# A change to a kernel

A Trainium2 kernel in Tile. Each change is traced through the code before it is run; then its result is given, and at the end why.

## The inputs

From the reference program:

~~~python
D_MODEL = 1024
BATCH = 1
SEQ = 256
DEPTH = 2
D_MIX = D_MODEL
SB_WIDTH = D_MIX // 2
CONV_WIDTH = D_MIX - SB_WIDTH
SB_HEAD_DIM = 64
SB_HEADS = SB_WIDTH // SB_HEAD_DIM
CONV_K = 3
Q_BLOCK = 128
D_FF = 7 * D_MODEL // 2
N_EXPERTS = 8
TOP_K = 2
D_PLE = 256
N_DENSE = (DEPTH + 1) // 2
N_MOE = DEPTH // 2
D_IN_PROJ = 3 * SB_WIDTH + 3 * CONV_WIDTH
EPS = 1e-6
kernel_name = "hybrid_stickbreak_shortconv_moe_ple"
_drawn_inputs = setup_inputs
def setup_inputs(seed: int = 0) -> dict:
    key = jax.random.key(seed)
    ks = jax.random.split(key, 24)
    def nrm(k, shape, scale):
        return jax.random.normal(k, shape, jnp.float32) * scale
    def gain(k, shape):
        return 1.0 + 0.02 * jax.random.normal(k, shape, jnp.float32)
    return {
        "x": nrm(ks[0], (BATCH, SEQ, D_MODEL), 1.0),
        "p": nrm(ks[1], (DEPTH, BATCH, SEQ, D_PLE), 1.0),
        "mix_norm_g": gain(ks[2], (DEPTH, D_MODEL)),
        "w_in": nrm(ks[3], (DEPTH, D_MODEL, D_IN_PROJ), D_MODEL ** -0.5),
        "q_norm_g": gain(ks[4], (DEPTH, SB_HEAD_DIM)),
        "k_norm_g": gain(ks[5], (DEPTH, SB_HEAD_DIM)),
        "conv_w": nrm(ks[6], (DEPTH, CONV_K, CONV_WIDTH), CONV_K ** -0.5),
        "conv_b": nrm(ks[7], (DEPTH, CONV_WIDTH), 0.02),
        "attn_out_g": gain(ks[8], (DEPTH, SB_WIDTH)),
        "conv_out_g": gain(ks[9], (DEPTH, CONV_WIDTH)),
        "w_o": nrm(ks[10], (DEPTH, D_MIX, D_MODEL), D_MIX ** -0.5),
        "ffn_norm_g": gain(ks[11], (DEPTH, D_MODEL)),
        "dense_w1": nrm(ks[12], (N_DENSE, D_MODEL, D_FF), D_MODEL ** -0.5),
        "dense_w3": nrm(ks[13], (N_DENSE, D_MODEL, D_FF), D_MODEL ** -0.5),
        "dense_w2": nrm(ks[14], (N_DENSE, D_FF, D_MODEL), D_FF ** -0.5),
        "router_w": nrm(ks[15], (N_MOE, D_MODEL, N_EXPERTS), D_MODEL ** -0.5),
        "moe_w1": nrm(ks[16], (N_MOE, N_EXPERTS, D_MODEL, D_FF), D_MODEL ** -0.5),
        "moe_w3": nrm(ks[17], (N_MOE, N_EXPERTS, D_MODEL, D_FF), D_MODEL ** -0.5),
        "moe_w2": nrm(ks[18], (N_MOE, N_EXPERTS, D_FF, D_MODEL), D_FF ** -0.5),
        "ple_norm_g": gain(ks[19], (DEPTH, D_MODEL)),
        "ple_gate_w": nrm(ks[20], (DEPTH, D_MODEL, D_MODEL), D_MODEL ** -0.5),
        "ple_proj_w": nrm(ks[21], (DEPTH, D_PLE, D_MODEL), D_PLE ** -0.5),
    }
def setup_inputs(seed=0):
    import zlib
    import numpy as np
    out = dict(_drawn_inputs(seed))
    spreads = {}
    factors = {'q_norm_g': 3.925,
     'k_norm_g': 7.594,
     'attn_out_g': 2.98,
     'conv_out_g': 2.71,
     'ple_norm_g': 29.512,
     'ffn_norm_g': 3.111}
    for name, (base, spread) in spreads.items():
        noise = np.random.default_rng([zlib.crc32(name.encode()), seed]).standard_normal(out[name].shape)
        drawn = base * np.exp(spread * noise) if base else spread * noise
        out[name] = __import__('jax').numpy.asarray(drawn.astype(out[name].dtype))
    for name, factor in factors.items():
        out[name] = (out[name] * factor).astype(out[name].dtype)
    return out
~~~

## The kernel

This version passes the check below. Parts that the changes do not touch are left out, as marked.

~~~python
from contextlib import ExitStack
import concourse.bass as bass
import concourse.tile as tile
from concourse import mybir
from concourse._compat import with_exitstack
F32 = mybir.dt.float32
BF16 = mybir.dt.bfloat16
F32R = mybir.dt.float32r
I32 = mybir.dt.int32
AF = mybir.ActivationFunctionType
ALU = mybir.AluOpType
AX = mybir.AxisListType
PSUM = bass.MemoryType.PSUM
P = 128
D = 1024
S = 256
# ... lines 17 to 22 stand in the diff
PART = 1024
NPART = 5
LOADS = (9, 14)
EMB = 2
EPS = 1e-6
G_MIX, G_FFN, G_PLE = 0, 16, 32
G_ATT, G_CONV = 48, 56
# ... lines 30 to 32 left out
NPAR = 164
C_ID, C_LT, C_IOTA, C_E = 0, 128, 256, 384
NCONST = 448
@with_exitstack
def trunk(ctx: ExitStack, tc: tile.TileContext, a, out):
# ... lines 38 to 41 left out
    rawp = pool("rawp", 14)
    wp = pool("wp", NPART)
    xp = pool("xp", 1)
    small = pool("small", 2)
    junkp = pool("junkp", 1)
    acc = pool("acc", 4, space=PSUM)
    mm = pool("mm", 2, space=PSUM)
    tp = pool("tp", 2, space=PSUM)
    tc.keep_in_program_order(nc.scalar.preload_act_table_set("natural_log_exp_and_others"))
    par = const.tile([P, NPAR], F32, name="par")
    nc.sync.dma_start(par, a["par"])
    cst = const.tile([P, NCONST], F32, name="cst")
    ident = cst[:, C_ID:C_ID + P]
    lt = cst[:, C_LT:C_LT + P]
    iota = cst[:, C_IOTA:C_IOTA + P]
    elow = cst[:, C_E:C_E + 64].rearrange("p (e f) -> p e f", f=NE)
    mhalf = const.tile([P, 8], F32, name="mhalf")
# ... lines 59 to 64 stand in the diff
    nc.vector.scalar_tensor_tensor(gqk, par[:, G_Q:G_Q + 2], 0.125, par[:, G_K:G_K + 2],
                                   op0=ALU.mult, op1=ALU.mult)
    h = [state.tile([P, D], F32, name=f"h{t}") for t in range(NT)]
    def load(src, w=2048, n=1):
        raw = rawp.tile([P, w], F32, tag="raw", name="raw")
        for i in range(n):
            cs = slice(i * w // n, (i + 1) * w // n)
            nc.sync.dma_start(raw[:, cs], src[:, cs])
        return raw
    def split(raw, w=PART, pieces=1, eng=nc.vector):
        wh = wp.tile([P, w], F32R, tag="wh", name="wh")
        wl = wp.tile([P, w], F32R, tag="wl", name="wl")
        n = w // pieces
        for i in range(pieces):
            cs = slice(i * n, (i + 1) * n)
            nc.scalar.copy(wh[:, cs], raw[:, cs])
            eng.tensor_sub(wl[:, cs], raw[:, cs], wh[:, cs].bitcast(F32))
        return wh, wl
# ... lines 83 to 85 left out
    for l in range(2):
        plan += [(a["w_in"][l, j, hf], 512 if j < 3 else S) for j in range(6) for hf in range(2)]
        plan += [(a["w_o"][l, n, i], 512) for i in range(2) for n in range(2)]
        for e in range(1 if l == 0 else NE):
            up = [a[n] if l == 0 else a[n][e] for n in (("d_w1", "d_w3") if l == 0 else ("m_w1", "m_w3"))]
            dn = a["d_w2"] if l == 0 else a["m_w2"][e]
            plan += [[(w[b, hf], 512) for w in up for hf in range(2)] + [(dn[b, hf], D) for hf in range(2)]
                     + (emb(l) if (l, e, b) in ((0, 0, NB - 2), (1, NE - 1, EMB - 1)) else [])
                     for b in range(NB)]
        plan += [(a["w_g"][l, n, hf], 512) for n in range(2) for hf in range(2)]
# ... lines 96 to 113 left out
    def loads(upto):
        for i in range(len(ready), min(upto, len(parts))):
            (src, n), c = parts[i]
            if i not in raws:
                w = src.shape[-1]
                raw = load(src, w, 2 if i < 4 else 1)
                for j in range(-(-w // PART)):
                    raws[i + j] = raw[:, j * PART:min(w, (j + 1) * PART)]
    def prepare(upto, eng=nc.vector):
        loads(upto)
        while len(ready) < min(upto, len(parts)):
            i = len(ready)
            n = parts[i][0][1]
            raw = raws.pop(i)
            ready.append([x.rearrange("p (k n) -> p k n", n=n) for x in split(raw, raw.shape[-1], pieces[0], eng)])
    def weights(src=None, n=None, once=False, keep=0):
        if src is not None:
            width = src.shape[-1]
            raw = load(src, width)
# ... lines 133 to 144 left out
        def at(k):
            c = k // kp
            if once and c not in seen:
                seen.add(c)
# ... lines 149 to 152 left out
    def mm3(ps, lh, ll, rh, rl, start, stop):
        nc.tensor.matmul(ps, ll, rh, start=start, stop=False)
        nc.tensor.matmul(ps, lh, rl, start=False, stop=False)
        nc.tensor.matmul(ps, lh, rh, start=False, stop=stop)
    def rstd(dst, ss, n):
        ms = small.tile(list(ss.shape), F32, tag="ms", name="ms")
        nc.vector.tensor_scalar(ms, ss, 1.0 / n, EPS, op0=ALU.mult, op1=ALU.add)
        nc.gpsimd.tensor_tensor(dst, ms, mhalf[:, 0:ss.shape[-1]], op=ALU.pow)
    class TokenRstd:
        def __init__(self, src=None):
            self.src = src or h
            self.ss = small.tile([P, 2, NT], F32, tag="ss", name="ss")
            self.r = None
        def part(self, n):
            for t in range(NT):
                junk = junkp.tile([P, 512], BF16, tag="junk", name="junk")
                nc.scalar.activation(junk, self.src[t][:, n * 512:(n + 1) * 512], AF.Square,
                                     accum_out=self.ss[:, n, t:t + 1])
        def done(self):
            nc.vector.tensor_add(self.ss[:, 0, :], self.ss[:, 0, :], self.ss[:, 1, :])
            self.r = small.tile([P, NT], F32, tag="r", name="r")
            rstd(self.r, self.ss[:, 0, :], D)
    def scaled_split(dh, dl, src, g):
# ... lines 176 to 183 stand in the diff
            self.h, self.l = x_tiles(raw)
            self.rs = TokenRstd(self.src)
        def step(self, k):
            pts = []
            for kk, (pl, tag) in enumerate(((tp, "t"), self.other)):
                pts.append(pl.tile([P, 512], F32, tag=tag, name="pt"))
                for t in range(NT):
                    nc.tensor.transpose(pts[kk][:, t * P:(t + 1) * P],
                                        self.src[t][:, (k + kk) * P:(k + kk + 1) * P], ident)
            for kk in range(2):
                scaled_split(self.h[:, k + kk, :], self.l[:, k + kk, :], pts[kk][:, 0:S],
                             par[:, self.g0 + k + kk:self.g0 + k + kk + 1])
        def rest(self):
            self.step(4)
            self.step(6)
# ... lines 199 to 201 left out
            self.rs.part(0)
            self.rs.part(1)
            self.rs.done()
    def run(chunks, between=()):
        between = dict(between)
        for i, c in enumerate(chunks):
            c()
            for f in between.get(i, ()):
                f()
    def gemm_tokens(xh, xl, k0s, pss, done, srcs=None, first=False, final=False):
        chunks = []
        held = {}
        def chunk(i, t, ks=range(4)):
            if t == 0 and 0 in ks:
                held[i] = weights(*((srcs[i], 512) if srcs is not None else ()))
            if i == 0 and t == 0 and 0 in ks:
                held["ps"] = pss()
            ts = slice(t * P, (t + 1) * P)
            for k in ks:
                kk = k0s[i] + k
                mm3(held["ps"][t], xh[:, kk, ts], xl[:, kk, ts], *held[i](k),
                    start=(i == 0 and k == 0), stop=(i == len(k0s) - 1 and k == 3))
            if i == len(k0s) - 1 and 3 in ks:
                done(t, held["ps"][t])
        def halves(i, t):
            if i == 0:
                held["c"] = [held["ps"][t], *pss(1)]
            for c in range(2):
                cs = slice(c * S, (c + 1) * S)
                ps = held["c"][c][:, 0:S]
                for k in range(4):
                    kk = k0s[i] + k
# ... lines 234 to 251 left out
    def mixer(l, xt, after):
        with tc.tile_pool(name="att", bufs=2) as ap, tc.tile_pool(name="att1", bufs=1) as a1:
            if l == 0:
                xh, xl = x_tiles()
                rs = TokenRstd()
                xsq = rawp.tile([P, KD, S], F32, tag="raw", name="xsq")
                raw = rawp.tile([P, 4, 512], F32, tag="raw", name="raw")
                xr = rawp.tile([P, KD, S], F32, tag="raw", name="xr")
                ready.extend([wp.tile([P, 2, 512], F32R, tag=n, name=n) for n in ("wh", "wl")] for _ in range(2))
# ... lines 261 to 265 left out
                for k in range(KD):
                    scaled_split(xh[:, k, :], xl[:, k, :], xr[:, k, :], par[:, G_MIX + k:G_MIX + k + 1])
                    if k < 4:
                        wh, wl = [x[:, k % 2, :] for x in ready[k // 2]]
# ... lines 270 to 275 left out
            else:
                xh, xl, rs = xt.h, xt.l, xt.rs
            qk = rawp.tile([P, 2, 4, S], F32, tag="raw", name="qk")
# ... lines 279 to 282 left out
                    t = rawp.tile([P, 2, 1024], F32, tag="raw", name="vg")
# ... lines 284 to 286 left out
            qn = rawp.tile([P, 2 * NT, 512], F32, tag="raw", name="qn")
            def tokens_in():
# ... lines 289 to 291 left out
                rs.r = small.tile([P, NT], F32, tag="r", name="r")
# ... lines 293 to 295 left out
                gt = rawp.tile([P, P], F32, tag="raw", name="gt")
# ... lines 297 to 302 left out
            def qkv_done(j):
                def done(t, ps):
                    rt = rs.r[:, t:t + 1]
                    if j == 2:
                        nc.scalar.activation(v_g()[0][:, t, :], ps, AF.Identity, scale=rt)
                        return
                    n = qn[:, j * NT + t, :]
                    nc.scalar.activation(n, ps, AF.Square, scale=rt)
                    s8 = small.tile([P, NH], F32, tag="s8", name="s8")
                    nc.vector.reduce_sum(s8, n.rearrange("p (a d) -> p a d", d=DH), axis=AX.X)
                    r8 = small.tile([P, NH], F32, tag="r8", name="r8")
                    rstd(r8, s8, DH)
                    nc.vector.tensor_scalar(r8, r8, rt, None, op0=ALU.mult)
                    nc.vector.tensor_mul(n.rearrange("p (a d) -> p a d", d=DH),
                                         ps.rearrange("p (a d) -> p a d", d=DH),
                                         r8.rearrange("p (a o) -> p a o", o=1).broadcast_to([P, NH, DH]))
                return done
            def head_T(j, t):
                def go():
                    pt = tp.tile([P, 512], F32, tag="t", name="pt")
# ... lines 323 to 356 left out
                z = acc.tile([P, 512], F32, tag="acc", name="z")
# ... lines 358 to 376 left out
                later = acc.tile([P, 512], F32, tag="acc", name="later")
# ... lines 378 to 401 left out
            def conv_chunk(j, c):
                if c % 2 == 0:
                    held["w"] = weights()
                ps = mm.tile([P, 512], F32, tag="mm", name="pu")
                ms = slice(c % 2 * P, (c % 2 + 1) * P)
                for k in range(KD):
                    wh, wl = held["w"](k)
# ... lines 409 to 467 left out
            def out_done(i, n):
                def done(t, ps):
                    def add():
                        hn = h[t][:, n * 512:(n + 1) * 512]
                        nc.vector.scalar_tensor_tensor(hn, ps, rm[i][:, t:t + 1], hn, op0=ALU.mult, op1=ALU.add)
                    if rm[i] is None:
                        wait.append(add)
                    else:
                        add()
                return done
            part = lambda i, n: gemm_tokens(mh, ml, (i * 4,), banks("po"), out_done(i, n))
# ... lines 479 to 490 left out
    def hidden_T(m, fp):
        pt = tp.tile([P, 512], F32, tag="t", name="pt")
        for c in range(4):
            nc.tensor.transpose(pt[:, c * P:(c + 1) * P], m[:, c * P:(c + 1) * P], ident)
        th = fp.tile([P, 4, P], F32R, tag="th", name="th")
        tl = fp.tile([P, 4, P], F32R, tag="tl", name="tl")
        pv = pt.rearrange("p (c q) -> p c q", q=P)
        nc.scalar.copy(th, pv)
        nc.vector.tensor_sub(tl, pv, th.bitcast(F32))
        return th, tl
    def dense(l, xt, fill, nxt):
        with tc.tile_pool(name="ffn", bufs=4) as fp:
            xh, xl = xt.h, xt.l
            accs = [[None] * 2 for _ in range(NT)]
            def down_part(b, hf, hts, w, n, t):
                if accs[t][n] is None:
                    accs[t][n] = acc.tile([P, 512], F32, tag="acc", name="y")
                th, tl = hts[t]
# ... lines 509 to 519 left out
            for b in range(NB):
# ... lines 521 to 525 left out
                def up_done(t, ps):
                    ms[t] = fp.tile([P, 512], F32, tag="m", name="m", bufs=2)
                    nc.vector.scalar_tensor_tensor(ms[t], ps, xt.rs.r[:, t:t + 1], ss[t],
                                                   op0=ALU.mult, op1=ALU.mult)
                c1 = gemm_tokens(xh, xl, (0, 4), banks("p1", mm, "mm"), gate_done)
                c3 = gemm_tokens(xh, xl, (0, 4), banks("p3", mm, "mm"), up_done)
# ... lines 532 to 534 left out
                elif b == 1:
                    between[0] = [lambda ms=first: prev.extend(hidden_T(ms[t], fp) for t in range(NT))]
                run(c1 + c3, between)
# ... lines 538 to 541 left out
                hts = [hidden_T(ms[0], fp)]
                down(b - 1, 1, prev)
                if b == NB - 1:
                    fill[0]()
                hts.append(hidden_T(ms[1], fp))
# ... lines 547 to 551 left out
            for n in range(2):
                for t in range(NT):
                    for hf in range(2):
                        down_part(NB - 1, hf, prev, w[hf], n, t)
                    if n == 1:
                        if x is None:
                            x = nxt()
                        x.step(t * 2)
                for t in range(NT):
                    hn = h[t][:, n * 512:(n + 1) * 512]
# ... lines 562 to 568 stand in the diff
                self.x[n] = rawp.tile([P, 2, NT, 512], F32R, tag="raw", name="hx")
        def part(self, n, t):
# ... lines 571 to 588 stand in the diff
                                 par[:, G_FFN + l * 8:G_FFN + l * 8 + 8]
                                 .rearrange("p (k o) -> p k o", o=1).broadcast_to([P, KD, NE]))
            self.bits = const.tile([P, 2, P], BF16, tag="bits", name="bits")
            nc.vector.tensor_copy(self.bits[:, 0, :], lt)
            nc.vector.tensor_copy(self.bits[:, 1, :], onesr.bitcast(F32))
        def half(self, n, t):
            pt = tp.tile([P, 4, P], F32, tag="t", name="pt")
            for k in range(4):
                nc.tensor.transpose(pt[:, k, :], h[t][:, (n * 4 + k) * P:(n * 4 + k + 1) * P], ident)
            ts = slice(t * P, (t + 1) * P)
            if t == 0:
                nc.scalar.copy(self.hT[:, n * 4:n * 4 + 4, ts], pt)
            else:
                nc.vector.tensor_copy(self.hT[:, n * 4:n * 4 + 4, ts], pt)
        def step(self, k):
            self.half(0, k // 2)
        def logits(self, n, t):
            for k in range(n * 4, n * 4 + 4):
                nc.tensor.matmul(self.lg[t][:, 0:NE], self.hT[:, k, t * P:(t + 1) * P], self.rg[:, k, :],
                                 start=(k == 0), stop=(k == KD - 1))
        def choose(self, mp, rp):
            self.mp, self.rp = mp, rp
            sh4 = [P, NT, NE, NE]
            lg = rp.tile([P, NT, NE], F32, tag="lg", name="lg")
            nc.scalar.copy(lg[:, 0, :], self.lg[0][:, 0:NE])
            nc.vector.tensor_copy(lg[:, 1, :], self.lg[1][:, 0:NE])
            own = lg.rearrange("p t (e o) -> p t e o", o=1).broadcast_to(sh4)
            oth = lg.rearrange("p t (o f) -> p t o f", o=1).broadcast_to(sh4)
            big = rp.tile(sh4, F32, tag="big", name="big")
            eq = rp.tile(sh4, F32, tag="eq", name="eq")
# ... lines 619 to 624 left out
            rank = rp.tile([P, NT, NE], F32, tag="rank", name="rank")
            nc.vector.reduce_sum(rank, big, axis=AX.X)
            sel = mp.tile([P, NT, NE], F32, tag="sel", name="sel")
            selb = rp.tile([P, NT, NE], BF16, tag="selb", name="selb")
            nc.vector.tensor_single_scalar(selb, rank, 1.5, op=ALU.is_lt)
            nc.vector.tensor_single_scalar(sel, rank, 1.5, op=ALU.is_lt)
            pp = tp.tile([P, 512], F32, tag="t", name="ppos")
            ltb, oneb = self.bits[:, 0, :], self.bits[:, 1, :]
            nc.tensor.matmul(pp[:, 0:8], ltb, selb[:, 0, :], start=True, stop=True)
            nc.tensor.matmul(pp[:, 8:16], ltb, selb[:, 1, :], start=True, stop=False)
            nc.tensor.matmul(pp[:, 8:16], oneb, selb[:, 0, :], start=False, stop=True)
            nc.tensor.matmul(pp[:, 16:24], oneb, selb[:, 0, :], start=True, stop=False)
            nc.tensor.matmul(pp[:, 16:24], oneb, selb[:, 1, :], start=False, stop=True)
            pos = mp.tile([P, NT, NE], F32, tag="pos", name="pos")
            nc.vector.tensor_copy(pos.rearrange("p t e -> p (t e)"), pp[:, 0:16])
            self.sel, self.pos, self.lgs, self.cnts = sel, pos, lg, pp
        def counts(self):
            cmax = self.rp.tile([P, 1], F32, tag="cmax", name="cmax")
# ... lines 643 to 653 stand in the diff
            gate = mp.tile([P, NT, NE], F32, tag="gate", name="gate")
            nc.vector.tensor_sub(gate, lg, bc(top))
            nc.scalar.activation(gate, gate, AF.Exp)
            nc.vector.tensor_mul(gate, gate, self.sel)
            den = rp.tile([P, NT], F32, tag="den", name="den")
            nc.vector.reduce_sum(den, gate, axis=AX.X)
            nc.vector.reciprocal(den, den)
            nc.vector.tensor_mul(gate, gate, bc(den))
            self.gate = gate
# ... lines 663 to 676 stand in the diff
                    pt = pl.tile([P, 512], F32, tag=tag, name="pg")
                pts.append(pt[:, 0:w] if apart else pt[:, kk * S:kk * S + w])
                i = 0
                for t in range(NT):
                    for src in self.parts.block(k + kk, t):
                        nc.tensor.matmul(pts[kk], src,
                                         self.sl[:, t, :, :].rearrange("p i s -> p (i s)"),
                                         start=(i == 0), stop=(i == 2 * NT - 1))
# ... lines 685 to 731 stand in the diff
                    mm3(ys[n], th[:, hf * 2 + c, :], tl[:, hf * 2 + c, :],
                        *[x[:, n * 512:(n + 1) * 512] for x in w(c)],
                        start=(b == 0 and hf == 0 and c == 0), stop=(b == NB - 1 and hf == 1 and c == 1))
        return [lambda: chunk(0), lambda: chunk(1)]
# ... lines 736 to 742 stand in the diff
    def combine(hin, hout, y, slT, gcol, n, pl=tp, tag="t", late=None):
        ns = slice(n * 512, (n + 1) * 512)
        for t in range(NT):
            pc = pl.tile([P, 512], F32, tag=tag, name="pc")
            nc.tensor.matmul(pc, slT[:, t * P:(t + 1) * P], y[1][:, ns], start=True, stop=False)
            nc.tensor.matmul(pc, slT[:, t * P:(t + 1) * P], y[0][:, ns], start=False, stop=True)
            add = (lambda t=t, pc=pc: nc.vector.scalar_tensor_tensor(
                hout[t][:, ns], pc, gcol(t), hin[t][:, ns], op0=ALU.mult, op1=ALU.add))
            if late is None:
                add()
            else:
                late.append(add)
# ... lines 755 to 760 stand in the diff
        def route(self):
            mp, rt = self.mp, self.rt
            n = len(ready)
            rt.logits(0, 0)
            rt.logits(0, 1)
            rt.rs.part(0)
            prepare(n + 1)
            rt.half(1, 0)
# ... lines 769 to 782 stand in the diff
            rt.gates()
            return g
        def main(self, first, fill):
            mp, rt = self.mp, self.rt
            col = lambda e: slice(e, e + 1)
            g = {0: first}
            sT = {}
            ys = {e: [] for e in range(NE)}
            yp = {e: [] for e in range(NE)}
            ht = None
            split = None
            def back(e, n, **where):
# ... lines 795 to 823 stand in the diff
                    if more:
                        if b == 4:
                            g[e // 2 + 1] = self.pair(e // 2 + 1, split)
                        elif b > 4:
                            g[e // 2 + 1].step((b - 5) * 4)
# ... lines 829 to 835 stand in the diff
                            for f in fill:
                                f()
# ... lines 838 to 843 stand in the diff
                for c in range(2):
                    mm3(ys[e][n], ht[0][:, hf * 2 + c, :], ht[1][:, hf * 2 + c, :],
                        *[x[:, n * 512:(n + 1) * 512] for x in w(c)], start=False, stop=(hf == 1 and c == 1))
            w = weights()
            down(w, 0, 0)
            down(w, 0, 1)
            w = weights()
            prepare(used[0] + 1)
            for n in range(2):
                down(w, 1, n)
                y_split(ys[e], yp[e], n)
            prepare(used[0] + 2, nc.gpsimd)
            late = []
            back(e, 0)
            back(e, 1, pl=acc, tag="acc", late=late)
# ... lines 859 to 886 stand in the diff
            if not st:
                st["pp"] = rawp.tile([P, NT, D], F32, tag="raw", name="pp")
                st["p"], st["w"] = [weights(*x) for x in srcs] if srcs else (weights(), weights(keep=1))
            ts = slice(t * P, (t + 1) * P)
            ns = slice(n * 512, (n + 1) * 512)
            ps = mm.tile([P, 512], F32, tag="mm", name="ppp")
            for k in range(2):
                mm3(ps, *[x[:, ts] for x in st["p"](k)], *[x[:, ns] for x in st["w"](k)],
                    start=(k == 0), stop=(k == 1))
            nc.scalar.copy(st["pp"][:, t, ns], ps)
        return [lambda t=t, n=n: go(t, n) for t in range(NT) for n in range(2)], lambda: st["pp"]
    def gated_embedding(l, pp, xt, p2, nxt=None, src=None):
        def done(n):
            def f(t, ps, part=range(2)):
                for c in part:
                    cs = slice(n * 512 + c * S, n * 512 + (c + 1) * S)
                    sg = p2.tile([P, S], F32, tag="sm"[c], name="sg")
                    src_ = ps[c] if isinstance(ps, list) else ps[:, c * S:(c + 1) * S]
                    nc.scalar.activation(sg, src_, AF.Sigmoid, scale=xt.rs.r[:, t:t + 1])
                    nc.vector.tensor_mul(sg, sg, pp()[:, t, cs])
                    if l == 0:
                        nc.vector.tensor_add(h[t][:, cs], h[t][:, cs], sg)
                    else:
                        nc.vector.tensor_add(sg, sg, xt.src[t][:, cs])
                        nc.sync.dma_start(out[t][:, cs], sg)
            return f
        c = []
        for n in range(2):
            c += gemm_tokens(xt.h, xt.l, (0, 4), banks("pgate"), done(n),
# ... lines 916 to 918 left out
        if nxt is not None:
            def make():
                res["x"] = nxt()
                res["x"].step(0)
            between[6] = [make, lambda: res["x"].step(2)]
        run(c, between)
        return res.get("x")
    with tc.manual_schedule(engines={mybir.EngineType.PE}):
        ffn = mixer(0, None, lambda: Transposed(G_FFN, (acc, "acc")))
        prep, pp = embedding()
        xt = dense(0, ffn, prep, lambda: Transposed(G_PLE, raw=True))
# ... lines 930 to 937 stand in the diff
            pieces[0] = 1
            def last(pp, src=None, late=()):
                xt = Transposed(G_PLE + 8, src=moe.out)
                xt.step(0)
                xt.step(2)
                for f in late:
                    f()
                gated_embedding(1, pp, xt, mp, None, src)
            with tc.manual_schedule(engines={mybir.EngineType.Activation, mybir.EngineType.DVE}):
                loads(len(ready) + 2 * LOADS[0])
                late = moe.main(moe.route(), prep)
# ... lines 949 to 955 stand in the diff
                last(pp, a["w_g"][1])
def _layout(inp):
    import numpy as np
    f = {k: np.asarray(v) for k, v in inp.items()}
    c = np.ascontiguousarray
    def rows(w, kb, nb):
# ... lines 962 to 967 left out
    def down(w):
        lead = w.shape[:-2]
        w = w.reshape(*lead, NB, 2, 2, P, D)
        i = len(lead)
        return c(w.transpose(*range(i), i, i + 1, i + 3, i + 2, i + 4).reshape(*lead, NB, 2, P, 2 * D))
# ... lines 973 to 975 left out
    par = np.empty((P, NPAR), np.float32)
    col = lambda g, n: g.reshape(2, n, P).transpose(2, 0, 1).reshape(P, 2 * n)
    par[:, G_MIX:G_MIX + 16] = col(f["mix_norm_g"], 8)
    par[:, G_FFN:G_FFN + 16] = col(f["ffn_norm_g"], 8)
    par[:, G_PLE:G_PLE + 16] = col(f["ple_norm_g"], 8)
    par[:, G_ATT:G_ATT + 8] = col(f["attn_out_g"], 4)
    par[:, G_CONV:G_CONV + 8] = col(f["conv_out_g"], 4)
    par[:, C_W:C_W + 24] = f["conv_w"].reshape(2, 3, 4, P).transpose(3, 0, 1, 2).reshape(P, 24)
    par[:, C_B:C_B + 8] = col(f["conv_b"], 4)
    par[:, G_Q:G_Q + 2] = np.concatenate([f["q_norm_g"], f["q_norm_g"]], 1).T
    par[:, G_K:G_K + 2] = np.concatenate([f["k_norm_g"], f["k_norm_g"]], 1).T
    par[:, ROUTER:ROUTER + 64] = f["router_w"][0].reshape(8, P, NE).transpose(1, 0, 2).reshape(P, 64)
# ... lines 988 to 1025 left out
~~~

## The check

Each version is built for the chip and then run in the instruction-level simulator with its race detector on. The run must end, and the outputs must be finite and agree with the reference within bounds. A version can fail by a data race, a semaphore race, a deadlock, NaN or inf, wrong values, a read of memory that it has not written, or a refusal by the build. The simulator fills memory that was never written with NaN and refuses most reads of bytes that still belong to an earlier tile. Tile gives a tile its slot at its first write; tiles of one tag take their slots in the order in which the code first writes them, while other ready work may be reordered; a deadlock over slots is found when the kernel is built.

## Change 1, to the kernel above

~~~diff
--- before.py
+++ after.py
@@ -17,6 +17,7 @@
 NT = S // P
 KD = D // P
 NE = 8
+CAP = 96
 NH = 8
 DH = 64
 NB = 7
@@ -59,6 +60,7 @@
     nc.vector.memset(mhalf, -0.5)
     gtr = const.tile([P, P], F32R, name="gtr")
     onesr = const.tile([P, P], F32R, name="onesr")
+    late_const = {}
     one1 = const.tile([P, 1], F32, name="one1")
     nc.vector.memset(one1, 1.0)
     gqk = const.tile([P, 2], F32, name="gqk")
@@ -176,8 +178,10 @@
         nc.scalar.activation(dh, src, AF.Identity, scale=g)
         nc.vector.scalar_tensor_tensor(dl, src, g, dh.bitcast(F32), op0=ALU.mult, op1=ALU.subtract)
     def x_tiles(raw=False):
-        return [rawp.tile([P, KD, S], F32R, tag="raw", name=n) if raw else xp.tile([P, KD, S], F32R, tag=n, name=n)
-                for n in ("xh", "xl")]
+        if raw:
+            return [rawp.tile([P, KD, S], F32R, tag="raw", name=n) for n in ("xh", "xl")]
+        x = xp.tile([P, 2, KD, S], F32R, tag="x", name="x")
+        return [x[:, 0], x[:, 1]]
     class Transposed:
         def __init__(self, g0, other=(mm, "mm"), raw=False, src=None):
             self.g0, self.other, self.src = g0, other, src or h
@@ -562,7 +566,8 @@
                     nc.vector.tensor_add(hn, hn, accs[t][n])
             return x
     class Parts:
-        def __init__(self):
+        def __init__(self, r):
+            self.r = r
             self.x = {}
         def half(self, n):
             if n not in self.x:
@@ -571,18 +576,17 @@
             self.half(n)
             hh, hl = self.x[n][:, 0, t, :], self.x[n][:, 1, t, :]
             hn = h[t][:, n * 512:(n + 1) * 512]
-            nc.scalar.copy(hh, hn)
-            nc.vector.tensor_sub(hl, hn, hh.bitcast(F32))
+            scaled_split(hh, hl, hn, self.r()[:, t:t + 1])
         def block(self, k, t):
             return [self.x[k // 4][:, i, t, k % 4 * P:(k % 4 + 1) * P] for i in (1, 0)]
     class Route:
         def __init__(self, l):
             self.l = l
             self.rs = TokenRstd()
-            self.split = Parts()
+            self.split = Parts(lambda: self.r)
             self.split.half(0)
             self.split.half(1)
-            self.hT = xp.tile([P, KD, S], F32, tag="xh", name="hT")
+            self.hT = xp.tile([P, KD, S], F32, tag="x", name="hT")
             self.lg = [mm.tile([P, 512], F32, tag="mm", name="plg") for _ in range(NT)]
             self.rg = const.tile([P, KD, NE], F32, tag="rg", name="rg")
             nc.vector.tensor_mul(self.rg, par[:, ROUTER:ROUTER + 64].rearrange("p (k e) -> p k e", e=NE),
@@ -643,11 +647,13 @@
             nc.vector.reduce_max(cmax, self.cnts[:, 16:24], axis=AX.X)
             self.cnt = self.mp.tile([P, 1], I32, tag="cnt", name="cnt")
             nc.vector.tensor_copy(self.cnt, cmax)
+        def factors(self, mp):
+            self.rs.done()
+            self.r = mp.tile([P, NT], F32, tag="rk", name="rk")
+            nc.vector.tensor_copy(self.r, self.rs.r)
         def gates(self):
-            mp, rp, r, lg = self.mp, self.rp, self.rs.r, self.lgs
+            mp, rp, r, lg = self.mp, self.rp, self.r, self.lgs
             bc = lambda c: c.rearrange("p (t o) -> p t o", o=1).broadcast_to([P, NT, NE])
-            self.r = mp.tile([P, NT], F32, tag="rk", name="rk")
-            nc.vector.tensor_copy(self.r, r)
             nc.vector.tensor_mul(lg, lg, bc(r))
             top = rp.tile([P, NT], F32, tag="top", name="top")
             nc.vector.reduce_max(top, lg, axis=AX.X)
@@ -663,14 +669,20 @@
     class Gather:
         def __init__(self, rt, pos, es, mp, parts, raw):
             self.rt, self.n, self.mp, self.parts = rt, len(es), mp, parts
-            self.sl = mp.tile([P, NT, self.n, P], F32R, tag="sl", name="sl")
+            self.sl = mp.tile([P, NT, self.n, CAP], F32R, tag="sl", name="sl")
             for t in range(NT):
                 for i, e in enumerate(es):
-                    nc.vector.tensor_scalar(self.sl[:, t, i, :], iota, pos[:, t, e], rt.sel[:, t, e],
+                    nc.vector.tensor_scalar(self.sl[:, t, i, :], iota[:, 0:CAP], pos[:, t, e], rt.sel[:, t, e],
                                             op0=ALU.is_equal, op1=ALU.mult)
-            self.h, self.l = x_tiles(raw)
+            if raw:
+                self.halves = [rawp.tile([P, 4, self.n, 2, CAP], F32R, tag="raw", name="xg") for _ in range(2)]
+            else:
+                x = xp.tile([P, 2, 4, self.n, 2, CAP], F32R, tag="x", name="xg")
+                self.halves = [x[:, 0], x[:, 1]]
+        def x(self, k, i):
+            return self.halves[k // 4][:, k % 4, i]
         def step(self, k, pl=tp, tag="t", apart=False):
-            w = self.n * P
+            w = self.n * CAP
             pts = []
             for kk in range(2):
                 if apart or not pts:
@@ -685,47 +697,62 @@
                         i += 1
             for kk in range(2):
                 gc = G_FFN + self.rt.l * 8 + k + kk
-                scaled_split(self.h[:, k + kk, 0:w], self.l[:, k + kk, 0:w], pts[kk],
-                             par[:, gc:gc + 1])
+                x = self.halves[k // 4][:, (k + kk) % 4]
+                scaled_split(x[:, :, 0, :], x[:, :, 1, :],
+                             pts[kk].rearrange("p (i s) -> p i s", s=CAP), par[:, gc:gc + 1])
         def slots(self, i):
             pt = tp.tile([P, 512], F32, tag="t", name="psl")
-            sl = [self.sl[:, t, i, :].bitcast(F32) for t in range(NT)]
             for t in range(NT):
-                nc.tensor.transpose(pt[:, t * P:(t + 1) * P], sl[t], ident)
-            for t in range(NT):
-                nc.tensor.matmul(pt[:, S:S + 1], sl[t], self.rt.r[:, t:t + 1], start=(t == 0), stop=(t == NT - 1))
-            slT = self.mp.tile([P, S], F32R, tag="slT", name="slT")
-            rk = self.mp.tile([P, 1], F32, tag="rslot", name="rslot")
-            nc.scalar.copy(rk, pt[:, S:S + 1])
-            nc.scalar.copy(slT, pt[:, 0:S])
-            return slT, rk
-    def expert_up(ws, b, g, i, rk, fp):
-        ts = slice(i * P, (i + 1) * P)
+                nc.tensor.transpose(pt[0:CAP, t * P:(t + 1) * P], self.sl[:, t, i, :].bitcast(F32), ident)
+            slT = self.mp.tile([CAP, S], F32R, tag="slT", name="slT")
+            nc.scalar.copy(slT, pt[0:CAP, 0:S])
+            return slT
+    def expert_up(ws, b, x, fp):
         st = {}
         def chunk(j, hf):
             if hf == 0:
-                st[j] = mm.tile([P, 512], F32, tag="mm", name="pe")
+                st[j] = [acc.tile([P, 512], F32, tag="acc", name="pe") for _ in range(2)]
             w = weights(ws[j](b, hf), 512) if ws else weights(once=True)
             for k in range(4):
                 kk = hf * 4 + k
-                mm3(st[j], g.h[:, kk, ts], g.l[:, kk, ts], *w(k),
-                    start=(kk == 0), stop=(kk == KD - 1))
+                wh, wl = w(k)
+                xk = x(kk)
+                for q in range(4):
+                    ps = st[j][q // 2]
+                    o = q % 2 * CAP
+                    qs = slice(q * P, (q + 1) * P)
+                    nc.tensor.matmul(ps[:, o:o + CAP], wl[:, qs], xk[:, 0, :], start=(kk == 0 and q % 2 == 0),
+                                     stop=False, skip_group_check=True)
+                    nc.tensor.matmul(ps[:, 0:4 * CAP].rearrange("p (a s) -> p a s", a=2)[:, :, o:o + CAP],
+                                     wh[:, qs], xk, start=False, stop=False, skip_group_check=True)
             if hf == 1:
-                if j == 0:
-                    st["s"] = fp.tile([P, 512], F32, tag="s", name="s")
-                    nc.scalar.activation(st["s"], st[0], AF.Silu, scale=rk())
-                else:
-                    st["m"] = fp.tile([P, 512], F32, tag="m", name="m")
-                    nc.vector.scalar_tensor_tensor(st["m"], st[1], rk(), st["s"], op0=ALU.mult, op1=ALU.mult)
-        return [lambda j=j, hf=hf: chunk(j, hf) for j in range(2) for hf in range(2)], st
+                st["lo", j] = fp.tile([P, 2, 2 * CAP], F32R, tag="lo", name="lo")
+                for i in range(2):
+                    nc.scalar.copy(st["lo", j][:, i, :], st[j][i][:, 2 * CAP:4 * CAP])
+        def fold(j):
+            for i in range(2):
+                nc.tensor.matmul(st[j][i][:, 0:2 * CAP], late_const["identr"], st["lo", j][:, i, :], start=False, stop=True,
+                                 skip_group_check=True)
+            if j == 0:
+                st["s"] = fp.tile([P, 2, 2 * CAP], F32, tag="s", name="s")
+                for i in range(2):
+                    nc.scalar.activation(st["s"][:, i, :], st[0][i][:, 0:2 * CAP], AF.Silu)
+                return
+            m = fp.tile([P, 4, CAP], F32, tag="m", name="m")
+            mf = m.rearrange("p q s -> p (q s)")
+            for i in range(2):
+                nc.vector.tensor_mul(mf[:, i * 2 * CAP:(i + 1) * 2 * CAP], st[1][i][:, 0:2 * CAP], st["s"][:, i, :])
+            th = fp.tile([P, 4, CAP], F32R, tag="th", name="th")
+            tl = fp.tile([P, 4, CAP], F32R, tag="tl", name="tl")
+            nc.scalar.copy(th, m)
+            nc.vector.tensor_sub(tl, m, th.bitcast(F32))
+            st["t"] = (th, tl)
+        return [lambda j=j, hf=hf: chunk(j, hf) for j in range(2) for hf in range(2)], fold, st
     def expert_down(w2, b, ht, ys):
-        st = []
         def chunk(hf):
-            if hf == 0:
-                st.extend(ht())
             if b == 0 and hf == 0:
-                ys.extend(acc.tile([P, 512], F32, tag="acc", name="y") for _ in range(2))
-            th, tl = st
+                ys.extend(mm.tile([P, 512], F32, tag="mm", name="y")[0:CAP, :] for _ in range(2))
+            th, tl = ht
             w = weights(w2(b, hf), D) if w2 else weights(once=True)
             for c in range(2):
                 for n in range(2):
@@ -736,7 +763,7 @@
     def y_split(ys, y, n):
         if not y:
             t = rawp.tile([P, 2, D], F32R, tag="raw", name="y")
-            y.extend((t[:, 0], t[:, 1]))
+            y.extend((t[0:CAP, 0], t[0:CAP, 1]))
         ns = slice(n * 512, (n + 1) * 512)
         nc.scalar.copy(y[0][:, ns], ys[n])
         nc.vector.tensor_sub(y[1][:, ns], ys[n], y[0][:, ns].bitcast(F32))
@@ -755,6 +782,8 @@
     class Moe:
         def __init__(self, rt, m1, mp):
             self.rt, self.m1, self.mp, self.out = rt, m1, mp, None
+            late_const["identr"] = m1.tile([P, P], F32R, tag="identr", name="identr")
+            nc.gpsimd.tensor_copy(late_const["identr"], ident)
         def pair(self, p, parts):
             return Gather(self.rt, self.rt.pos, [slice(e, e + 1) for e in (2 * p, 2 * p + 1)], self.mp,
                           parts, p % 2 == 1)
@@ -769,14 +798,16 @@
             rt.half(1, 1)
             rt.logits(1, 0)
             rt.logits(1, 1)
+            rt.rs.part(1)
+            rt.factors(mp)
+            loads(n + 2 * LOADS[1])
+            rt.split.part(0, 0)
+            rt.split.part(0, 1)
+            rt.choose(mp, self.m1)
+            g = self.pair(0, rt.split)
             rt.split.part(1, 0)
             rt.split.part(1, 1)
-            loads(n + 2 * LOADS[1])
-            rt.choose(self.m1, self.m1)
-            g = self.pair(0, rt.split)
             rt.counts()
-            rt.rs.part(1)
-            rt.rs.done()
             prepare(n + 2)
             for i, k in enumerate(range(0, KD, 2)):
                 g.step(k, *((acc, "acc") if i % 2 else (tp, "t")), apart=True)
@@ -795,29 +826,29 @@
                 if self.out is None:
                     t = rawp.tile([P, NT, D], F32, tag="raw", name="hout")
                     self.out = [t[:, 0], t[:, 1]]
-                combine(self.out if e else h, self.out, yp[e], sT[e][0], lambda t: rt.gate[:, t, col(e)], n, **where)
+                combine(self.out if e else h, self.out, yp[e], sT[e], lambda t: rt.gate[:, t, col(e)], n, **where)
             for e in range(NE):
+                xg = lambda k, e=e: g[e // 2].x(k, e % 2)
                 for b in range(NB):
-                    up, st = expert_up(None, b, g[e // 2], e % 2, lambda: sT[e][1], mp)
+                    up, fold, st = expert_up(None, b, xg, mp)
                     pe_, pb = (e, b - 1) if b else (e - 1, NB - 1)
-                    dn = expert_down(None, pb, lambda: ht, ys[pe_]) if pe_ >= 0 else ()
+                    dn = expert_down(None, pb, ht, ys[pe_]) if pe_ >= 0 else ()
                     up[0]()
                     more = e % 2 == 1 and e < NE - 1
                     if more and b == 4:
-                        split = Parts()
+                        split = Parts(lambda: rt.r)
                         split.part(0, 0)
                         split.part(0, 1)
                     if more and b == 5:
                         split.part(1, 0)
                         split.part(1, 1)
-                    if (e, b) == (0, 1):
-                        ht = hidden_T(ht, mp)
                     if b == 0:
                         sT[e] = g[e // 2].slots(e % 2)
                     up[1]()
                     if b == 1 and e:
                         back(e - 1, 0)
                     up[2]()
+                    fold(0)
                     if b == 1 and e:
                         back(e - 1, 1)
                     up[3]()
@@ -829,7 +860,7 @@
                             g[e // 2 + 1].step((b - 5) * 4 + 2)
                     if dn:
                         dn[0]()
-                    ht = hidden_T(st["m"], mp) if dn else st["m"]
+                    fold(1)
                     if dn:
                         dn[1]()
                         if (e, b) == (NE - 1, EMB):
@@ -838,6 +869,7 @@
                         if pb == NB - 1:
                             y_split(ys[pe_], yp[pe_], 0)
                             y_split(ys[pe_], yp[pe_], 1)
+                    ht = st["t"]
             e = NE - 1
             ahead[0] = 1
             def down(w, hf, n):
@@ -859,28 +891,31 @@
             return late
         def over(self):
             rt, mp = self.rt, self.mp
-            pos2 = self.m1.tile([P, NT, NE], F32, tag="pos2", name="pos2")
-            nc.vector.tensor_single_scalar(pos2, rt.pos, float(-P), op=ALU.add)
-            split = Parts()
+            split = Parts(lambda: rt.r)
             for n in range(2):
                 for t in range(NT):
                     split.part(n, t)
-            with tc.For_i(0, NE, 1) as e:
-                ce = bass.ds(e, 1)
-                g = Gather(rt, pos2, [ce], mp, split, False)
-                for k in range(0, KD, 2):
-                    g.step(k)
-                slT, rk = g.slots(0)
-                ys, y = [], []
-                w = lambda name: (lambda b, hf: a[name][ce, b, hf].rearrange("o p n -> (o p) n"))
-                for b in range(NB):
-                    up, st = expert_up([w("m_w1"), w("m_w3")], b, g, 0, lambda: rk, mp)
-                    run(up)
-                    ht = hidden_T(st["m"], mp)
-                    run(expert_down(w("m_w2"), b, lambda: ht, ys))
-                for n in range(2):
-                    y_split(ys, y, n)
-                    combine(self.out, self.out, y, slT, lambda t: rt.gate[:, t, ce], n)
+            for past in range(CAP, S, CAP):
+                pos2 = self.m1.tile([P, NT, NE], F32, tag="pos2", name="pos2")
+                nc.vector.tensor_single_scalar(pos2, rt.pos, float(-past), op=ALU.add)
+                with tc.For_i(0, NE, 1) as e:
+                    ce = bass.ds(e, 1)
+                    g = Gather(rt, pos2, [ce], mp, split, False)
+                    for k in range(0, KD, 2):
+                        g.step(k)
+                    slT = g.slots(0)
+                    ys, y = [], []
+                    w = lambda name: (lambda b, hf: a[name][ce, b, hf].rearrange("o p n -> (o p) n"))
+                    for b in range(NB):
+                        up, fold, st = expert_up([w("m_w1"), w("m_w3")], b, lambda k: g.x(k, 0), mp)
+                        run(up[0:2])
+                        fold(0)
+                        run(up[2:4])
+                        fold(1)
+                        run(expert_down(w("m_w2"), b, st["t"], ys))
+                    for n in range(2):
+                        y_split(ys, y, n)
+                        combine(self.out, self.out, y, slT, lambda t: rt.gate[:, t, ce], n)
     def embedding(srcs=None):
         st = {}
         def go(t, n):
@@ -930,8 +965,6 @@
         with tc.tile_pool(name="ple2", bufs=2) as p2:
             mix = gated_embedding(0, pp, xt, p2, lambda: Transposed(G_MIX + 8))
         rt = mixer(1, mix, lambda: Route(1))
-        rt.split.part(0, 0)
-        rt.split.part(0, 1)
         with tc.tile_pool(name="moe1", bufs=1) as m1, tc.tile_pool(name="moe2", bufs=2) as mp:
             prep, pp = embedding()
             moe = Moe(rt, m1, mp)
@@ -949,7 +982,7 @@
                 ahead[0] = 3
                 last(pp, late=late)
             n = nc.values_load(rt.cnt[0:1, 0:1], min_val=0, max_val=S)
-            with tc.If(n > P):
+            with tc.If(n > CAP):
                 moe.over()
                 prep, pp = embedding(emb(1))
                 run(prep)
~~~

### Trace

1. Hunks in order.
 - `CAP = 96` and an empty `late_const` dict.
 - `x_tiles`: one `xp` tile, tag `x`, [P,2,KD,S], replaces tags `xh`/`xl`.
 - `Parts(r)`: the halves are now scaled by `rt.r`. `hT` takes tag `x`.
 - `factors` creates `rk` earlier, and `gates` uses it.
 - `Gather`: `sl` has CAP slots; `xg` interleaves h and l; `slots` drops the `rslot` matmul.
 - `expert_up`: output is transposed, in two `acc` banks per j, with `lo` and `fold`.
 - `expert_down`: `ys` moves from `acc` to `mm`, rows 0:CAP.
 - `y_split` takes CAP rows; `Moe` makes `identr`; `route` is reordered; `main` calls the folds; `over` loops past 96 and 192; the two early `split.part` calls go; `n > CAP`.

2. `xp` bytes. `x_tiles` takes 2·8·256·4 = 16384 B, equal to the old `xh`+`xl` at 8192 each. `hT` is 8192 and `xg` is 2·4·2·2·96·4 = 12288, so both fit the slot. The `hT` readers are the logits matmuls, the last being `rt.logits(1, 1)`, which precedes `self.pair(0, rt.split)` and its first `g.step`. Pair 2 writes `x` from e=3, b=5, after experts 0 and 1 last read pair 0. An odd pair takes two raw tiles of 4·2·2·96·4 = 6144 B, within the 8192 B raw slot. The slot order holds.

3. Is `self.r` written before `split.part` reads it? `route` runs `rs.part(1)`, then `factors` (`rs.done()`, copy into `rk`), then `split.part(0, 0)`. `rs.part(0)` stands earlier. Parts halves 0 and 1 are all filled before the first `g.step`. `choose(mp, self.m1)` puts `sel`/`pos` in `mp`, made once. `pp`, held in `tp` until `counts`, meets no other `tp` write in between. Each read has its writer.

4. Do the written-bits work in `expert_up`? For kk=0, q=0: `wl·xh` with start=True covers columns 0:96 and clears the bank's bits. Then `wh` times [xh|xl] writes 0:96 (bits set: add) and 192:288 (bits clear: overwrite). q=1: `wl·xh` goes to 96:192, clear, overwrite; `wh` adds there and overwrites 288:384. q=2 starts the second bank likewise. The Trainium skill's PSUM page gives exactly this rule, one `first_mm` per bank with later disjoint columns overwriting. At kk=7 every column accumulates. No column other than 0:384 is read.

5. `fold`: `lo` holds columns 192:384, and `identr` times `lo` adds to 0:192, giving wl·xh + wh·xh + wh·xl. `identr` comes from a gpsimd copy of SBUF `ident`, legal there. For j=0, Silu fills `s`; for j=1, `tensor_mul` takes one PSUM input and one SBUF input. `m` is [P,4,96] in q order, and `th[:, hf*2+c, :]` is a [128,96] stationary giving 96 output rows, matching `ys[...][0:CAP, :]`. Token scaling formerly through `rk()` is now in `Parts`. The values agree with the old computation.

6. `slots` transposes [128,96] into pt[0:96, 128 columns], and `slT` [96,256] multiplies `y` rows 0:96. Partition ranges agree. In `over`, offsets 96 and 192 with 96 slots cover up to 256 tokens; the pass-specific positions are `pos - past`.

7. `acc` occupancy: four banks. `up[0]` takes two for j=0, `up[2]` two for j=1. `fold(0)` comes after `up[2]` and frees j=0's pair through Silu; `fold(1)` frees j=1's. Next b's `up[0]` needs the first pair, already freed. `back` in the loop uses the default `tp`. No blockage here.

8. `mm` occupancy: `mm = pool("mm", 2, space=PSUM)`, and 4+2+2 fills the eight banks, so two slots. Now `ys.extend(mm.tile([P, 512], F32, tag="mm", name="y")...` takes both for the expert. First write: for expert e, at b=1 (pb=0) in `dn[0]`. Last read: `y_split` when pb is 6. For e=0 to 6 that is at b=0 of e+1, before `ys[e+1]` is written at b=1. So consecutive experts hand over cleanly. Does anything else want tag `mm` in between?

9. Yes: `if (e, b) == (NE - 1, EMB): for f in fill: f()`, with EMB=2 and `fill` being `prep` from `embedding()`. Each `go` does `ps = mm.tile([P, 512], F32, tag="mm", name="ppp")`, then `mm3(ps, ...)`. At e=7, b=2, `dn` serves pb=1. `ys[7]` was first written at b=1, so both `mm` slots hold `y` tiles whose accumulation still has pb=2 to 6 to come.

10. Could those slots be released before `ppp`? The readers of `ys[7]` are the `y_split` calls in the tail `for n in range(2): down(w, 1, n); y_split(...)`. The first runs after `down(w, 1, 0)`, whose matmuls stand after the fill on the tensor queue. PE order is fixed by `with tc.manual_schedule(engines={mybir.EngineType.PE})`, so those matmuls cannot pass the `ppp` matmuls. `ppp` waits for a `y` slot; the `y` slot waits for matmuls behind `ppp`. The cycle is closed on every schedule. Before the change `ys` sat in `acc` and the `mm` tiles were short-lived `pe` banks, so the fill had slots.

11. Remaining places. The tail uses `back(e, 1, pl=acc, tag="acc")` after all up banks are done, and `last` uses `mm` after `y_split`. In `over`, `embedding` runs after the loop, when `ys` is free. SBUF in `mp` per buffer: `s`, `m`, `th`, `tl` and `sl` each drop by 512 B, while `lo` adds 1536, a net saving; `identr` adds 512 B once. Space gives no refusal on the printed lines.

12. Ranking: arithmetic, written-bits, shapes and legality hold where printed. The one fault is the two-slot `mm` tag, held wholly by `ys[7]` while the embedding fill requests a third tile ahead of the matmuls that would free it. It is certain, and the builder's slot allocation should report it as a deadlock before any simulation.

Verdict before the run: it deadlocks (chance of passing: 4 in 100).

### Result

The version deadlocked.

~~~text
DeadlockException: Deadlock detected!
Tile hx_4696 (needed by I-4847, InstActivation from kernel.py::178) is waiting for a slot of tag 'raw' of pool 'rawp' (bufs=14); all of that tag's slots are held by raw_4772, raw_4774, raw_4776, raw_4778, raw_4780, raw_4782, raw_4784, raw_4786, raw_4788, raw_4837, raw_4839, raw_4841, raw_4843, raw_4845.
If the tiles on a line above must be live at the same time, raise bufs= for their tag or give some of them another tag.
  line 1055, in kernel: with tile.TileContext(nc) as tc:
~~~

## Trying a fix

`hx` is a `Parts` half, wanted by the activation in `scaled_split`. The fourteen holders are nine `raw` tiles from `loads(len(ready) + 2 * LOADS[0])` and five from `loads(n + 2 * LOADS[1])`. The change moved all four `rt.split.part` calls behind the second `loads`, so both halves are first written after the pool is full. `prepare(n + 2)`, which splits the first half of the oldest `raw`, stands later in the fixed Activation order. A repair must write both halves before those five loads: nine plus two leaves room for three, and the last two wait for later releases. Moving `loads` after only one half would still block the other.

Steps 9 and 10 name a second slot cycle, `ppp` against `ys[7]` in `mm`; `acc` is idle at that fill, whereas `dense` holds `acc` and keeps `mm`.

~~~diff
--- before.py
+++ after.py
@@ -801,5 +801,4 @@
             rt.rs.part(1)
             rt.factors(mp)
-            loads(n + 2 * LOADS[1])
             rt.split.part(0, 0)
             rt.split.part(0, 1)
@@ -808,4 +807,5 @@
             rt.split.part(1, 0)
             rt.split.part(1, 1)
+            loads(n + 2 * LOADS[1])
             rt.counts()
             prepare(n + 2)
@@ -917,5 +917,5 @@
                         y_split(ys, y, n)
                         combine(self.out, self.out, y, slT, lambda t: rt.gate[:, t, ce], n)
-    def embedding(srcs=None):
+    def embedding(srcs=None, pl=mm, tag="mm"):
         st = {}
         def go(t, n):
@@ -925,5 +925,5 @@
             ts = slice(t * P, (t + 1) * P)
             ns = slice(n * 512, (n + 1) * 512)
-            ps = mm.tile([P, 512], F32, tag="mm", name="ppp")
+            ps = pl.tile([P, 512], F32, tag=tag, name="ppp")
             for k in range(2):
                 mm3(ps, *[x[:, ts] for x in st["p"](k)], *[x[:, ns] for x in st["w"](k)],
@@ -967,5 +967,5 @@
         rt = mixer(1, mix, lambda: Route(1))
         with tc.tile_pool(name="moe1", bufs=1) as m1, tc.tile_pool(name="moe2", bufs=2) as mp:
-            prep, pp = embedding()
+            prep, pp = embedding(pl=acc, tag="acc")
             moe = Moe(rt, m1, mp)
             pieces[0] = 1
~~~

Both `hx` halves now take slots ten and eleven, and the waiting loads depend only on `prepare` and the gather. At the fill both folds have read all four `acc` banks, so `ppp` finds slots, and its copies free them before the next `up[0]`. The `dense` and `over` fills keep `mm`. The remaining risk is a third fault, such as the unfinished accumulation groups read by `lo`, which no run has yet reached. Chance of passing: 66 in 100.

The patched version passed the check.

The run confirms that both slot cycles are gone in the patched version, which was not run on a chip. It cures them; neither hunk was tested alone, so no run shows that the `acc` one is needed; that rests on the code of steps 8 to 10. The nine-and-five split by call, stated as fact, rests partly on left-out lines. The "must" of the try is too strict: three of the five loads could stand ahead of both halves, since nine, three and two make fourteen. Given up: five loads now stand behind the parts and `choose`. Moving half 1's parts ahead of `choose` would let them stand earlier.

## Why change 1 failed

By the check's rules, tiles of one tag are first written in code order, and a tile takes its slot at that first write, not where `Route` creates it. Before the change, half 0 was split ahead of `Moe` and half 1 ahead of this `loads`, so only later raws had to wait. In `mm`, too, a slot cannot come free through matmuls that the fixed tensor order puts behind the waiting tile.

On a chip. The build stops while the instructions are being ordered, so no program exists and nothing reaches a chip.

The trace in hindsight. The verdict, a deadlock, was right, but the cause given was not the one reported: the trace blamed `mm`, the message names `raw` of `rawp`. Step 12 is false where it says "The one fault is the two-slot `mm` tag". Step 1 noted "`route` is reordered", but step 3 tested writers and the `tp` slot of `pp`, and never counted `rawp` slots at the moved `loads`.

The fault of steps 8 to 10 follows from the code; the build stopped on the other tag, so it was not run alone. The patched version avoids it by giving `ppp` to `acc`. The recounts 12288, 6144 and 1536 B hold.

To carry over. When a change moves the first writes of tiles that share a tag, prefetch loads included, count the slots held at each first write against `bufs`. Where they are all taken, check that the last use of one of the holders does not itself have to wait for the waiting write, through data or through a fixed engine order.
